# A change to a kernel

A Trainium2 kernel in Tile. Each change is traced through the code before it is run; then its result is given, and at the end why.

## The inputs

From the reference program:

~~~python
D_MODEL = 1024
BATCH = 1
SEQ = 512
DEPTH = 2
BLOCK = 128
EPS = 1e-6
NEG = -1e30
MLA_HEADS = 8
MLA_Q_RANK = 256
MLA_KV_RANK = 128
MLA_NOPE = 64
MLA_ROPE = 32
MLA_V = 64
MLA_WIDTH = MLA_HEADS * MLA_V
ROPE_THETA = 10000.0
SWA_HEADS = 8
SWA_KV_HEADS = 2
SWA_GROUP = SWA_HEADS // SWA_KV_HEADS
SWA_HEAD_DIM = 64
SWA_WINDOW = 128
SWA_WIDTH = SWA_HEADS * SWA_HEAD_DIM
SWA_KV_WIDTH = SWA_KV_HEADS * SWA_HEAD_DIM
DIFF_HEADS = 4
DIFF_HEAD_DIM = 64
DIFF_WIDTH = DIFF_HEADS * 2 * DIFF_HEAD_DIM
REL_BUCKETS = 32
REL_MAX_DIST = 128
REL_HEADS = SWA_HEADS + DIFF_HEADS
N_BRANCH = 3
IN_SPLITS = (MLA_Q_RANK, MLA_KV_RANK, MLA_ROPE, MLA_WIDTH,
             SWA_WIDTH, SWA_KV_WIDTH, SWA_KV_WIDTH, SWA_WIDTH,
             DIFF_WIDTH, DIFF_WIDTH, DIFF_WIDTH, DIFF_WIDTH,
             N_BRANCH * D_MODEL)
IN_COLS = sum(IN_SPLITS)
kernel_name = "hybrid_mla_swa_diff_encoder"
_drawn_inputs = setup_inputs
def setup_inputs(seed: int = 0) -> dict:
    key = jax.random.key(seed)
    ks = jax.random.split(key, 24)
    D, L = D_MODEL, DEPTH
    nrm = jax.random.normal
    f32 = jnp.float32
    return {
        "x": nrm(ks[0], (BATCH, SEQ, D), f32),
        "c": nrm(ks[1], (BATCH, D), f32),
        "w_ada": nrm(ks[2], (L, D, 3 * D), f32) * (0.5 * D ** -0.5),
        "b_ada": nrm(ks[3], (L, 3 * D), f32) * 0.01,
        "g_pre": 1.0 + 0.1 * nrm(ks[4], (L, D), f32),
        "g_post": 1.0 + 0.1 * nrm(ks[5], (L, D), f32),
        "w_in": nrm(ks[6], (L, D, IN_COLS), f32) * D ** -0.5,
        "g_q": 1.0 + 0.1 * nrm(ks[7], (L, MLA_Q_RANK), f32),
        "w_uq": nrm(ks[8], (L, MLA_Q_RANK, MLA_HEADS * (MLA_NOPE + MLA_ROPE)), f32) * MLA_Q_RANK ** -0.5,
        "g_kv": 1.0 + 0.1 * nrm(ks[9], (L, MLA_KV_RANK), f32),
        "w_ukv": nrm(ks[10], (L, MLA_KV_RANK, MLA_HEADS * (MLA_NOPE + MLA_V)), f32) * MLA_KV_RANK ** -0.5,
        "sink": nrm(ks[11], (L, SWA_HEADS), f32) * 0.5,
        "lam_q1": nrm(ks[12], (L, DIFF_HEAD_DIM), f32) * 0.1,
        "lam_k1": nrm(ks[13], (L, DIFF_HEAD_DIM), f32) * 0.1,
        "lam_q2": nrm(ks[14], (L, DIFF_HEAD_DIM), f32) * 0.1,
        "lam_k2": nrm(ks[15], (L, DIFF_HEAD_DIM), f32) * 0.1,
        "g_sub": 1.0 + 0.1 * nrm(ks[16], (L, 2 * DIFF_HEAD_DIM), f32),
        "w_o_mla": nrm(ks[17], (L, MLA_WIDTH, D), f32) * MLA_WIDTH ** -0.5,
        "w_o_swa": nrm(ks[18], (L, SWA_WIDTH, D), f32) * SWA_WIDTH ** -0.5,
        "w_o_diff": nrm(ks[19], (L, DIFF_WIDTH, D), f32) * DIFF_WIDTH ** -0.5,
        "w_out": nrm(ks[20], (L, D, D), f32) * D ** -0.5,
        "rel_bias": nrm(ks[21], (REL_BUCKETS, REL_HEADS), f32) * 0.5,
    }
def setup_inputs(seed=0):
    import zlib
    import numpy as np
    out = dict(_drawn_inputs(seed))
    spreads = {}
    factors = {'b_ada': 3.018,
     'g_q': 8.0,
     'g_kv': 3.418,
     'sink': 32.763,
     'lam_q1': 3.156,
     'lam_k2': 13.18,
     'lam_q2': 2.846,
     'g_sub': 3.778,
     'rel_bias': 3.085}
    for name, (base, spread) in spreads.items():
        noise = np.random.default_rng([zlib.crc32(name.encode()), seed]).standard_normal(out[name].shape)
        drawn = base * np.exp(spread * noise) if base else spread * noise
        out[name] = __import__('jax').numpy.asarray(drawn.astype(out[name].dtype))
    for name, factor in factors.items():
        out[name] = (out[name] * factor).astype(out[name].dtype)
    return out
~~~

## The kernel

This version passes the check below. Parts that the changes do not touch are left out, as marked.

~~~python
import math
from contextlib import ExitStack, contextmanager, nullcontext
import numpy as np
import concourse.bass as bass
import concourse.tile as tile
from concourse import mybir
from concourse._compat import with_exitstack
from concourse.masks import make_identity
F32 = mybir.dt.float32
F32R = mybir.dt.float32r
AF = mybir.ActivationFunctionType
ALU = mybir.AluOpType
AX = mybir.AxisListType
P = 128
S = 512
D = 1024
KT = D // P
NT = S // P
DEPTH = 2
EPS = 1e-6
NEG = -1e30
C_MLA = 0
N_MLA = 416
C_ZA = 416
C_QB = 928
C_KB = 1440
C_VB = 1568
C_ZB = 1696
C_QC = 2208
C_KC = 2720
C_VC = 3232
C_ZC = 3744
C_G = 4256
PR_SHIFT = 0
PR_SCALE = 8
PR_GPRE = 16
PR_GQ = 48
PR_GKV = 52
PR_GSUB = 54
PR_ROWS = 56
PR_STEP = {PR_SHIFT: 32, PR_SCALE: 32, PR_GPRE: 8, PR_GQ: 2, PR_GKV: 1, PR_GSUB: 1}
@with_exitstack
def hybrid_kernel(ctx, tc, x, c, w_ada, b_ada, g_pre, g_post, w_in, g_q, w_uq, g_kv, w_ukv,
# ... lines 44 to 46 left out
    sb = ctx.enter_context(tc.tile_pool(name="sb", bufs=1))
    ps = ctx.enter_context(tc.tile_pool(name="ps", bufs=1, space=bass.MemoryType.PSUM))
    dr = ctx.enter_context(tc.tile_pool(name="dr", bufs=1, space=bass.MemoryType.DRAM))
    pe, act, dve, pool, sp = nc.tensor, nc.scalar, nc.vector, nc.gpsimd, nc.sync
    count = [0]
    BUFS = dict(wr=2, wh=3, wl=3, big=8, op=12, u=8, zz=4, o=4, p=2, pt=6, tf=2, ta=2, x5=2)
    def T(tag, shape, dt=F32, bufs=None):
        count[0] += 1
        return sb.tile(shape, dt, tag=tag, name=f"{tag}_{count[0]}",
                       bufs=bufs or BUFS.get(tag, 1))
    def stat(n):
        return T("st", [P, n], F32, 24)
    PB = dict(dn=2, pj=1, av=1, sc=2, tr=2)
    def Q(tag):
        count[0] += 1
        return ps.tile([P, S], F32, tag=tag, name=f"ps_{tag}_{count[0]}", bufs=PB[tag])
    def f(ap):
        return ap.bitcast(F32)
    def act_copy(out_, in_, scale=1.0):
        return act.activation(out=out_, in_=in_, func=AF.Copy, scale=scale)
    def sub(out_, a, b, eng=None):
        return (eng or dve).tensor_tensor(out=out_, in0=a, in1=b, op=ALU.subtract)
    def mm3(o, ah, al, bh, bl, start, stop):
        pe.matmul(o, ah, bh, start=start, stop=False)
        pe.matmul(o, ah, bl, start=False, stop=False)
        pe.matmul(o, al, bh, start=False, stop=stop)
    fence = []
    @contextmanager
    def behind(*ins):
        with ExitStack() as es:
            for i in ins or fence:
                es.enter_context(tc.issue_after(i.ins))
            yield
    units = []
    def wunit(parts, big=False):
        raw = T("wr", [P, 1024])
        h = T("big" if big else "wh", [P, 1024], F32R)
        lw = T("big" if big else "wl", [P, 1024], F32R)
        n = parts[-1][1]
        with tc.high_priority(offset=WOFF[0]):
            for lo, hi, src, shp in parts:
                dst = raw[:, lo:hi]
                if shp:
                    dst = dst.rearrange("p (a b) -> p a b", a=shp)
                units.append(sp.dma_start(out=dst, in_=src))
            with behind():
                act_copy(h[:, :n], raw[:, :n])
                sub(lw[:, :n], raw[:, :n], f(h[:, :n]))
        return h, lw
    WOFF = [100]
    mhalf = T("mhalf", [P, 8])
    epsc = T("epsc", [P, 1])
    cT = T("cT", [P, KT])
    cact = T("cact", [P, KT])
    amul = [T(f"amul{l}", [P, KT]) for l in range(DEPTH)]
    ashf = [T(f"ashf{l}", [P, KT]) for l in range(DEPTH)]
    lamc = T("lamc", [P, 2 * DEPTH])
    sinkt = T("sinkt", [P, 24])
    ident = T("ident", [P, P])
    make_identity(nc, ident)
    ones = T("ones", [P, P])
    dve.memset(ones, 1.0)
    onesr = T("onesr", [P, P], F32R)
    dve.tensor_copy(out=onesr, in_=ones)
    dve.memset(mhalf, -0.5)
    dve.memset(epsc, EPS)
    x1d = dr.tile([S, D], F32, tag="x1d", name="x1d")
    xin = [x, x1d]
    xout = [x1d, out]
    loads = []
    def mod_load(l, j, n, tags):
        tags = iter(tags)
        res = []
        for which in range(2):
            raws = [T(next(tags), [P, KT // n, n * P]) for _ in range(n)]
            for i, raw in enumerate(raws):
                loads.append(sp.dma_start(out=raw, in_=w_ada[l].rearrange("(p k) b -> p k b", k=KT)
                             [:, i * (KT // n):(i + 1) * (KT // n),
                              which * D + j * P:which * D + (j + n) * P]))
            res.append([raws[k * n // KT][:, k % (KT // n)] for k in range(KT)])
        return res
    xt0 = [T("big", [P, D]) for _ in range(NT)]
    sp.dma_start(out=cT, in_=c.rearrange("b (p k) -> p (b k)", k=KT))
    src0 = mod_load(0, 0, 1, ("wh", "wl"))
    prm = [T("tf", [P, P]) for _ in range(2)]
    sp.dma_start(out=prm[0][0:16, :], in_=b_ada[0, 0:2 * D].rearrange("(a b) -> a b", b=P))
    sp.dma_start(out=prm[0][16:32, :], in_=g_pre.rearrange("l (a b) -> (l a) b", b=P))
    for k, src, n in ((PR_GQ, g_q, 2), (PR_GKV, g_kv, 1), (PR_GSUB, g_sub, 1)):
        pool.dma_start(out=prm[1][k - 32:k - 32 + n * DEPTH, :],
                       in_=src.rearrange("l (a b) -> (l a) b", b=P))
    pool.dma_start(out=prm[1][0:16, :], in_=b_ada[1, 0:2 * D].rearrange("(a b) -> a b", b=P))
    for t in range(NT):
        sp.dma_start(out=xt0[t], in_=x[t * P:(t + 1) * P, :])
    prT = []
    for i, n in enumerate((32, PR_ROWS - 32)):
        prps = Q("tr")
        pe.transpose(prps[:, 0:n], prm[i][0:n, :], ident[0:n, 0:n])
        prT.append(T(f"prT{i}", [P, 32])[:, 0:n])
        dve.tensor_copy(out=prT[i], in_=prps[:, 0:n])
    def par(l, k, i=0, n=1):
        lo = k + l * PR_STEP[k] + i
        return prT[lo // 32][:, lo % 32:lo % 32 + n]
    th = stat(KT)
    act.activation(out=th, in_=cT, func=AF.Tanh, scale=0.5)
    dve.scalar_tensor_tensor(out=cact, in0=th, scalar=1.0, in1=cT, op0=ALU.add, op1=ALU.mult)
    dve.tensor_scalar(out=cact, in0=cact, scalar1=0.5, scalar2=None, op0=ALU.mult)
    stts, amuls, sums = [], [], []
    def mod_chunk(l, j, n, srcs, on_pe):
        pst = Q("tr")
        accs = []
        for which in range(2):
            src = srcs[which]
            if which in on_pe:
                for k in range(KT):
                    pe.matmul(pst[:, which * n:which * n + 1], src[k], cact[:, k:k + 1],
                              start=k == 0, stop=k == KT - 1)
                continue
            acc = T("o", [P, S])[:, 0:n * P]
            accs.append((which, src, acc))
        for k in range(KT):
            for which, src, acc in accs:
                with behind(*(stts if k < 4 else amuls)[-1:]) if stts else nullcontext():
                    if k == 0:
                        end = dve.tensor_scalar(out=acc, in0=src[0], scalar1=cact[:, 0:1],
                                                scalar2=None, op0=ALU.mult)
                    else:
                        end = dve.scalar_tensor_tensor(out=acc, in0=src[k],
                                                       scalar=cact[:, k:k + 1], in1=acc,
                                                       op0=ALU.mult, op1=ALU.add)
        stts.append(end)
        for which, src, acc in accs:
            for i in range(n):
                mm = pe.matmul(pst[:, which * n + i:which * n + i + 1],
                               acc[:, i * P:(i + 1) * P], ones[:, 0:1], start=True, stop=True)
        js = slice(j, j + n)
        dve.tensor_tensor(out=ashf[l][:, js], in0=pst[:, 0:n],
                          in1=par(l, PR_SHIFT, j, n), op=ALU.add)
        dve.scalar_tensor_tensor(out=amul[l][:, js], in0=pst[:, n:2 * n], scalar=1.0,
                                 in1=par(l, PR_SCALE, j, n),
                                 op0=ALU.add, op1=ALU.add)
        end = dve.tensor_tensor(out=amul[l][:, js], in0=amul[l][:, js],
                          in1=par(l, PR_GPRE, j, n), op=ALU.mult)
        sums.append(mm)
        amuls.append(end)
    def mod_rows(l, which):
        acc = T("big", [P, D])
        for k in range(KT):
            raw = T("wr", [P, 1024])
            sp.dma_start(out=raw, in_=w_ada[l].rearrange("(p k) b -> p k b", k=KT)
                         [:, k, which * D:(which + 1) * D])
            if k == 0:
                dve.tensor_scalar(out=acc, in0=raw, scalar1=cact[:, 0:1], scalar2=None,
                                  op0=ALU.mult)
            else:
                dve.scalar_tensor_tensor(out=acc, in0=raw, scalar=cact[:, k:k + 1], in1=acc,
                                         op0=ALU.mult, op1=ALU.add)
            yield acc
    def mod_late(l):
        for q in range(4):
            which, j = q // 2, 4 * (q % 2)
            acc = T("u" if q < 2 else "big", [P, S])
            for k in range(0, KT, 2):
                raw = T("wr", [P, 2, S])
                sp.dma_start(out=raw, in_=w_ada[l].rearrange("(p k) b -> p k b", k=KT)
                             [:, k:k + 2, q * S:(q + 1) * S])
                if k == 0:
                    dve.tensor_scalar(out=acc, in0=raw[:, 0], scalar1=cact[:, 0:1],
                                      scalar2=None, op0=ALU.mult)
                for i in range(k == 0, 2):
                    dve.scalar_tensor_tensor(out=acc, in0=raw[:, i],
                                             scalar=cact[:, k + i:k + i + 1], in1=acc,
                                             op0=ALU.mult, op1=ALU.add)
                yield
            pst = Q("dn")
            for i in range(4):
                pe.matmul(pst[:, i:i + 1], acc[:, i * P:(i + 1) * P], ones[:, 0:1],
                          start=True, stop=True)
            js = slice(j, j + 4)
            if which == 0:
                dve.tensor_tensor(out=ashf[l][:, js], in0=pst[:, 0:4],
                                  in1=par(l, PR_SHIFT, j, 4), op=ALU.add)
            else:
                dve.scalar_tensor_tensor(out=amul[l][:, js], in0=pst[:, 0:4], scalar=1.0,
                                         in1=par(l, PR_SCALE, j, 4),
                                         op0=ALU.add, op1=ALU.add)
                dve.tensor_tensor(out=amul[l][:, js], in0=amul[l][:, js],
                                  in1=par(l, PR_GPRE, j, 4), op=ALU.mult)
    bg = []
    gate_acc = [None]
    def background(l, late):
        yield from late
        for a in mod_rows(l, 2):
            yield
        gate_acc[0] = a
    def bg_step(n=1):
        for _ in range(n):
            if bg and next(bg[0], bg) is bg:
                bg.clear()
    def gate_rows(l):
        bg_step(100)
        acc = gate_acc[0]
        gg = []
        for hf in range(2):
            lo = hf * S
            g = T("x5", [P, 896])
            sp.dma_start(out=g[:, :S], in_=b_ada[l:l + 1, 2 * D + lo:2 * D + lo + S]
                         .broadcast_to([P, S]))
            gp = T("tf", [P, S])
            sp.dma_start(out=gp, in_=g_post[l:l + 1, lo:lo + S].broadcast_to([P, S]))
            pg = Q("sc")
            ah = T("pt", [P, S], F32R)
            al = T("pt", [P, S], F32R)
            act_copy(ah, acc[:, lo:lo + S])
            sub(al, acc[:, lo:lo + S], f(ah))
            pe.matmul(pg, onesr, ah, start=True, stop=False)
            pe.matmul(pg, onesr, al, start=False, stop=True)
            dve.tensor_tensor(out=g[:, :S], in0=pg, in1=g[:, :S], op=ALU.add)
            dve.tensor_tensor(out=g[:, :S], in0=g[:, :S], in1=gp, op=ALU.mult)
            gg.append(g[:, :S])
        return gg
    def rms_cols(ssq, n, cols):
        ms = stat(cols)
        rs = stat(cols)
        for i in range(cols):
            dve.tensor_scalar(out=ms[:, i:i + 1], in0=ssq[:, i:i + 1], scalar1=1.0 / n[i],
                              scalar2=EPS, op0=ALU.mult, op1=ALU.add)
        pool.tensor_tensor(out=rs, in0=ms, in1=mhalf[:, 0:cols], op=ALU.pow)
        return rs
    def rms_of(ms, eps):
        me, rs = stat(1), stat(1)
        dve.tensor_scalar(out=me, in0=ms, scalar1=eps, scalar2=None, op0=ALU.add)
        pool.tensor_tensor(out=rs, in0=me, in1=mhalf[:, 0:1], op=ALU.pow)
        return rs
    def normed(xt):
        xn = T("big", [P, D])
        ms = stat(1)
        act.activation(out=xn, in_=xt, func=AF.Square, scale=D ** -0.5, accum_out=ms)
        rs = rms_of(ms, EPS)
        dve.tensor_scalar(out=xn, in0=xt, scalar1=rs[:, 0:1], scalar2=None, op0=ALU.mult)
        return xn
    def new_hT():
        return T("hTh", [P, KT, S], F32R), T("hTl", [P, KT, S], F32R)
    ZK = 3
    AT = {0: (0,), 1: (1,), 2: (2,), 4: (3,)}
    CH = [(1, 1, ("wh", "wl"), (1,)),
          (2, 2, ("wh", "wl", "big", "big"), ()), (4, 2, ("big",) * 4, ()),
          (6, 2, ("big",) * 4, ())]
    def layer0_input():
        hh, hl = new_hT()
        mod_chunk(0, 0, 1, src0, ())
        xn = [normed(xt0[t]) for t in range(NT)]
        trs = [Q(g) for g in ("sc", "sc", "pj", "av", "dn", "dn", "tr", "tr")]
        for t in range(NT):
            for j in range(KT):
                pe.transpose(trs[j][:, t * P:(t + 1) * P], xn[t][:, j * P:(j + 1) * P], ident)
        xT = [T("op", [P, S]) for _ in range(KT)]
        for j in range(1, KT):
            act_copy(xT[j], trs[j])
        acc = acc4(True)
        zp = [Q("dn"), Q("dn"), Q("tr")]
        ws = mla_in_weights(0)
        for j in range(KT):
            w = next(ws)
            zr = T("tf", [P, S])[:, 0:ZK * P]
            zh = T("pt", [P, S], F32R)
            zl = T("pt", [P, S], F32R)
            sp.dma_start(out=zr, in_=w_in[0][j * P:(j + 1) * P, C_ZA:C_ZA + ZK * P])
            act_copy(zh[:, 0:ZK * P], zr)
            sub(zl[:, 0:ZK * P], zr, f(zh[:, 0:ZK * P]), pool)
            for i in AT.get(j, ()):
                mod_chunk(0, *CH[i][0:2], mod_load(0, *CH[i][0:3]), CH[i][3])
            act.activation(out=xT[j], in_=xT[j] if j else trs[0], func=AF.Identity,
                           scale=amul[0][:, j:j + 1], bias=ashf[0][:, j:j + 1])
            act_copy(hh[:, j], xT[j])
            sub(hl[:, j], xT[j], f(hh[:, j]))
            mla_in_step(acc, w, j, hh, hl)
            with behind(sums[-1]) if j == 1 else nullcontext():
                for i in range(ZK):
                    cs_ = slice(i * P, (i + 1) * P)
                    mm3(zp[i], zh[:, cs_], zl[:, cs_], hh[:, j], hl[:, j], j == 0, j == KT - 1)
        return hh, hl, acc, [silu_of(T("zz", [P, S]), z) for z in zp]
    def boundary_tok(l, t, xt, hh, hl):
        xn = normed(xt)
        for hf in range(2):
            tr = Q("tr")
            hx = T("ta", [P, 4, P])
            for k in range(4):
                j = hf * 4 + k
                pe.transpose(tr[:, k * P:(k + 1) * P], xn[:, j * P:(j + 1) * P], ident)
            for k in range(4):
                j = hf * 4 + k
                if hf == 0:
                    dve.tensor_scalar(out=hx[:, k], in0=tr[:, k * P:(k + 1) * P],
                                      scalar1=amul[l][:, j:j + 1], scalar2=ashf[l][:, j:j + 1],
                                      op0=ALU.mult, op1=ALU.add)
                else:
                    act.activation(out=hx[:, k], in_=tr[:, k * P:(k + 1) * P], func=AF.Identity,
                                   scale=amul[l][:, j:j + 1], bias=ashf[l][:, j:j + 1])
            dh = hh[:, hf * 4:hf * 4 + 4, t * P:(t + 1) * P]
            dl = hl[:, hf * 4:hf * 4 + 4, t * P:(t + 1) * P]
            ia = act_copy(dh, hx)
            iv = sub(dl, hx, f(dh))
        return ia, iv
    rq = T("rq", [P, S])
    rk = T("rk", [P, NT, 64])
    lam_neg = []
    gsub = []
    bias_s = []
    bias_d = []
    def setup_small():
        sp.dma_start(out=rk, in_=rope_k.rearrange("(t p) c -> p t c", p=P))
        sp.dma_start(out=rq, in_=rope_q)
        sp.dma_start(out=sinkt[:, 0:DEPTH * 8], in_=sink.rearrange("(o l) h -> o (l h)", o=1).broadcast_to([P, DEPTH * 8]))
        for l in range(DEPTH):
            li = 0.8 - 0.6 * math.exp(-0.3 * l)
            lt = T("tf", [P, 4, 64])
            for i, src in enumerate((lam_q1, lam_k1, lam_q2, lam_k2)):
                sp.dma_start(out=lt[:, i], in_=src[l:l + 1, :].broadcast_to([P, 64]))
            e = stat(2)
            for i in range(2):
                dve.tensor_tensor(out=lt[:, 2 * i], in0=lt[:, 2 * i], in1=lt[:, 2 * i + 1],
                                  op=ALU.mult)
                dve.tensor_reduce(out=e[:, i:i + 1], in_=lt[:, 2 * i], axis=AX.X, op=ALU.add)
            act.activation(out=e, in_=e, func=AF.Exp)
            nl = lamc[:, 2 * l:2 * l + 1]
            dve.tensor_scalar(out=nl, in0=e[:, 1:2], scalar1=e[:, 0:1], scalar2=-li,
                              op0=ALU.subtract, op1=ALU.add)
            lam_neg.append(nl)
            gs = lamc[:, 2 * l + 1:2 * l + 2]
            dve.tensor_scalar(out=gs, in0=par(l, PR_GSUB), scalar1=0.5 * (1.0 - li), scalar2=None,
                              op0=ALU.mult)
            gsub.append(gs)
    def setup_bias():
        oh = T("wr", [P, 1024])
        sp.dma_start(out=oh[0:33, 0:1023], in_=onehot)
        rb = T("rb", [P, 12])
        sp.dma_start(out=rb[0:32, :], in_=rel_bias)
        dve.memset(rb[32:33, 0:8], 1.0)
        dve.memset(rb[32:33, 8:12], 0.0)
        bt = T("wr", [P, 1024])
        for lo, hi in ((0, 512), (512, 1023)):
            pb = Q("dn")
            pe.matmul(pb[0:12, 0:hi - lo], rb[0:33, :], oh[0:33, lo:hi], start=True, stop=True)
            dve.tensor_copy(out=bt[0:12, lo:hi], in_=pb[0:12, 0:hi - lo])
        bd = dr.tile([12, 1024], F32, tag="bd", name="bd")
        sp.dma_start(out=bd[:, 0:1023], in_=bt[0:12, 0:1023])
        for h in range(8):
            at = yield
            d2 = dr.tile([P, 512], F32, tag=f"bs{h}", name=f"bs{h}")
            with behind(at):
                sp.dma_start(out=d2[:, 0:511], in_=bd[h:h + 1, 256:767].broadcast_to([P, 511]))
            bias_s.append(d2)
        for h in range(4):
            at = yield
            d2 = dr.tile([P, 1024], F32, tag=f"bq{h}", name=f"bq{h}")
            with behind(at):
                sp.dma_start(out=d2[:, 0:1023], in_=bd[8 + h:9 + h, 0:1023].broadcast_to([P, 1023]))
            bias_d.append(d2)
    def skewed(d2, pitch, n):
        a = d2[0:1, :]
        return bass.AP(tensor=a.tensor, offset=a.offset + 127, ap=[[pitch, P], [1, n]])
    def softmax_tail(p_, s_, n):
        rr = stat(n)
        dve.reciprocal(out=rr, in_=s_)
        return rr
    def proj_T(l, col, hh, hl):
        wh, wl = wunit([(0, 1024, w_in[l][:, col:col + P].rearrange("(k p) c -> p k c", p=P), KT)])
        acc = Q("dn")
        for k in range(KT):
            mm3(acc, wh[:, k * P:(k + 1) * P], wl[:, k * P:(k + 1) * P], hh[:, k], hl[:, k],
                k == 0, k == KT - 1)
        return acc
    def silu_z(l, col, hh, hl):
        zz = T("zz", [P, S])
        z = proj_T(l, col, hh, hl)
        return silu_of(zz, z)
    def silu_of(zz, z):
        act.activation(out=zz, in_=z, func=AF.Tanh, scale=0.5)
        dve.scalar_tensor_tensor(out=zz, in0=zz, scalar=1.0, in1=z, op0=ALU.add, op1=ALU.mult)
        return zz
    def split_u(o):
        uh = T("u", [P, S], F32R)
        ul = T("u", [P, S], F32R)
        act_copy(uh, o)
        sub(ul, o, f(uh))
        return uh, ul
    def gate_tanh(l, b, j, hh, hl):
        g = proj_T(l, C_G + b * D + j * P, hh, hl)
        t = T("tf", [P, S])
        act.activation(out=t, in_=g, func=AF.Tanh, scale=0.5)
        return t
    early = {}
    NB_EARLY = 6
    NC_LATE = 3
    FN = 1
    MPOS = (5, 6, 7, 8, 9, 10, 11, 12)
    ZBS = 1
    def gates_early(l, hh, hl, some):
        for j in range(NB_EARLY):
            d = dr.tile([P, S], F32, tag=f"gb{l}_{j}", name=f"gb{l}_{j}", bufs=1)
            early[l, 1, j] = d
            t = gate_tanh(l, 1, j, hh, hl)
            act.dma_start(out=d, in_=t)
            some(j)
        for j in range(NC_LATE, KT):
            d = dr.tile([P, S], F32, tag=f"gc{l}_{j}", name=f"gc{l}_{j}", bufs=1)
            early[l, 2, j] = d
            t = gate_tanh(l, 2, j, hh, hl)
            act.dma_start(out=d, in_=t)
            some(8 + j)
    def gates_late(l, hh, hl):
        t4 = T("p", [P, 4, S])
        for j in range(4):
            if (l, 2, j) in early:
                sp.dma_start(out=t4[:, j], in_=early[l, 2, j])
            else:
                g = proj_T(l, C_G + 2 * D + j * P, hh, hl)
                act.activation(out=t4[:, j], in_=g, func=AF.Tanh, scale=0.5)
        return t4
    def merge_steps(l, b, w_o, u, hh, hl, m, res, t4=None):
        last = b == 2
        for j in range(KT):
            if b < 2:
                bg_step()
            if last:
                if j == 4:
                    t4 = T("p", [P, 4, S])
                    for i in range(4):
                        sp.dma_start(out=t4[:, i], in_=early[l, 2, 4 + i])
                t = t4[:, j % 4]
            elif (l, b, j) in early:
                t = T("tf", [P, S])
                sp.dma_start(out=t, in_=early[l, b, j])
            else:
                t = gate_tanh(l, b, j, hh, hl)
            if j % 2 == 0:
                wh, wl = wunit([(0, 1024, w_o[l][:, j * P:(j + 2) * P]
                                 .rearrange("(k p) c -> p k c", p=P), 4)])
            if b == 0 and j % 2 == 0:
                m.append(T("big", [P, 2, S]))
            if last:
                mh = T("op", [P, S], F32R)
                ml = T("op" if j < 4 else "pt", [P, S], F32R)
            o = Q("dn")
            for k in range(4):
                lo = k * 256 + (j % 2) * P
                mm3(o, wh[:, lo:lo + P], wl[:, lo:lo + P], u[k][0], u[k][1], k == 0, k == 3)
            if b == 0:
                dve.scalar_tensor_tensor(out=m[j // 2][:, j % 2], in0=t, scalar=1.0, in1=o,
                                         op0=ALU.add, op1=ALU.mult)
            else:
                mj = m[j // 2][:, j % 2]
                dve.scalar_tensor_tensor(out=t, in0=t, scalar=1.0, in1=o,
                                         op0=ALU.add, op1=ALU.mult)
                if last:
                    pool.tensor_tensor(out=t, in0=t, in1=mj, op=ALU.add)
                    act_copy(mh, t, 0.5)
                    dve.scalar_tensor_tensor(out=ml, in0=t, scalar=0.5, in1=f(mh),
                                             op0=ALU.mult, op1=ALU.subtract)
                    res.append((mh, ml))
                else:
                    dve.tensor_tensor(out=mj, in0=mj, in1=t, op=ALU.add)
            yield
    def merge(*args, t4=None):
        res = []
        for _ in merge_steps(*args, res, t4):
            pass
        return res
    def mla_in_weights(l):
        wts = []
        for k in range(0, KT, 2):
            raw = T("wr", [P, 1024])
            rv = raw[:, :2 * N_MLA].rearrange("p (k c) -> p k c", k=2)
            sp.dma_start(out=rv, in_=w_in[l][k * P:(k + 2) * P, C_MLA:C_MLA + N_MLA]
                         .rearrange("(k p) c -> p k c", p=P))
            if k % 4 == 0:
                lt = T("p", [P, 4, S], F32R)
            for i in range(2):
                h = T("u", [P, S], F32R)
                lw = lt[:, k % 4 + i]
                act_copy(h[:, :N_MLA], rv[:, i])
                sub(lw[:, :N_MLA], rv[:, i], f(h[:, :N_MLA]), pool if l == 0 else dve)
                wts.append((h, lw))
            yield wts[k]
            yield wts[k + 1]
    def acc4(first):
        return [Q("sc" if first else "dn") for _ in range(2)] + [Q("pj"), Q("av")]
    def mla_in_step(acc, w, k, hh, hl):
        for t in range(NT):
            mm3(acc[t][:, :N_MLA], hh[:, k, t * P:(t + 1) * P], hl[:, k, t * P:(t + 1) * P],
                w[0][:, :N_MLA], w[1][:, :N_MLA], k == 0, k == KT - 1)
    def mla_inputs(l, acc, rest):
        cl = [T("big", [P, 2, S], F32R) for _ in range(3)]
        kp = T("kp", [P, S], F32R)
        for t in range(NT):
            a = acc[t]
            cn = T('ta' if t < 2 else 'pt', [P, S])
            ssq = stat(2)
            act.activation(out=cn[:, 0:256], in_=a[:, 0:256], func=AF.Square,
                           accum_out=ssq[:, 0:1])
            act.activation(out=cn[:, 256:384], in_=a[:, 256:384], func=AF.Square,
                           accum_out=ssq[:, 1:2])
            rs = rms_cols(ssq, [256, 128], 2)
            act_copy(cn[:, 0:256], a[:, 0:256], rs[:, 0:1])
            act_copy(cn[:, 256:384], a[:, 256:384], rs[:, 1:2])
            ro = T("ro", [P, 96], F32, 2)
            dve.tensor_tensor(out=ro[:, 0:32], in0=a[:, 384:416], in1=rk[:, t, 0:32], op=ALU.mult)
            dve.tensor_tensor(out=ro[:, 32:48], in0=a[:, 400:416], in1=rk[:, t, 32:48],
                              op=ALU.mult)
            dve.tensor_tensor(out=ro[:, 48:64], in0=a[:, 384:400], in1=rk[:, t, 48:64],
                              op=ALU.mult)
            for i in range(2):
                dve.tensor_tensor(out=cn[:, 384 + 32 * i:416 + 32 * i], in0=ro[:, 0:32],
                                  in1=ro[:, 32:64], op=ALU.add)
            tr = Q("tr")
            for i in range(3):
                pe.transpose(tr[:, i * P:(i + 1) * P], cn[:, i * P:(i + 1) * P], ident)
            ins = pe.transpose(tr[0:64, 384:512], cn[:, 384:448], ident)
            if rest:
                rest(t, ins)
            ts_ = slice(t * P, (t + 1) * P)
            for i in range(3):
                act_copy(cl[i][:, 0, ts_], tr[:, i * P:(i + 1) * P])
                sub(cl[i][:, 1, ts_], tr[:, i * P:(i + 1) * P], f(cl[i][:, 0, ts_]))
            act_copy(kp[0:64, ts_], tr[0:64, 384:512])
            sub(kp[64:128, ts_], tr[0:64, 384:512], f(kp[0:64, ts_]))
        return cl, kp
    def mla_v(l, cl):
# ... lines 575 to 585 left out
        for t in range(NT):
            a = Q("sc")
            ts_ = slice(t * P, (t + 1) * P)
            mm3(a, cl[2][:, 0, ts_], cl[2][:, 1, ts_], h[:, 0:512], h[:, 512:1024], True, True)
            vt = T("big", [P, 8, P], F32R)
            av = a.rearrange("p (h b) -> p h b", h=8)
            act_copy(vt[:, :, 0:64], av)
# ... lines 593 to 595 left out
    def mla_pair_weights(l, p, tag="pt"):
        raw = T(tag, [P, S])
        qraw = raw[:, 0:384].rearrange("p (k c) -> p k c", k=2)
        kraw = T(tag, [P, S])[:, 0:256]
        with behind(loads[-2]) if l == 0 else nullcontext():
            sp.dma_start(out=qraw, in_=w_uq[l][:, p * 192:(p + 1) * 192]
                         .rearrange("(k p) c -> p k c", p=P))
# ... lines 603 to 623 left out
    def pipelined(first, second, n):
        prev = first(0)
        for i in range(n):
            nxt = first(i + 1) if i + 1 < n else None
            second(i, prev)
            prev = nxt
    def transposed_block(blocks):
        tr = Q("tr")
        for i, b in enumerate(blocks):
            pe.transpose(tr[:, i * P:(i + 1) * P], b, ident)
        ph = T("pt", [P, S], F32R)
        pl = T("pt", [P, S], F32R)
        act_copy(ph, tr)
        sub(pl, tr, f(ph))
        return ph, pl
    def av_step(av, v, ph, pl, first, last):
        if not last:
            pe.matmul(av, v, ph, start=first, stop=False)
            pe.matmul(av[0:64], v[:, 0:64], pl, start=False, stop=False)
        else:
            pe.matmul(av[0:64], v[:, 0:64], pl, start=False, stop=False)
            pe.matmul(av, v, ph, start=False, stop=True)
# ... lines 646 to 648 left out
        def weights(p):
            if p < 4 and p not in wts:
                wts[p] = mla_pair_weights(l, p)
# ... lines 652 to 701 left out
        def second(h, pr):
            i = h % 2
            op = o_all[h // 2]
            av = Q("av")
            for kb in range(NT):
                ph, pl = transposed_block([pr[:, t, kb * P:(kb + 1) * P] for t in range(NT)])
                av_step(av, v[kb][:, h], ph, pl, kb == 0, kb == NT - 1)
            ol = T("ta", [P, S])
            act_copy(ol[0:64], av[64:128])
            dve.tensor_tensor(out=op[i * 64:(i + 1) * 64], in0=av[0:64], in1=ol[0:64], op=ALU.add)
# ... lines 712 to 715 left out
    def gate_u(o, zz):
        dve.scalar_tensor_tensor(out=o, in0=o, scalar=0.5, in1=zz, op0=ALU.mult, op1=ALU.mult)
        return split_u(o)
    def stack_q(l, col, hh, hl):
        qq = [T("op", [P, S], F32R) for _ in range(2)]
        src = proj_T(l, col, hh, hl)
        for i in range(2):
            q = qq[i]
            hi = slice(i * 64, i * 64 + 64)
            lo = slice(64 - i * 64, 128 - i * 64)
            act_copy(q[hi], src[hi], 0.125)
            dve.scalar_tensor_tensor(out=q[lo], in0=src[hi], scalar=0.125, in1=f(q[hi]),
                                     op0=ALU.mult, op1=ALU.subtract)
        return qq
    def stack_k(src, i, kh):
        hi = slice(i * 64, i * 64 + 64)
        lo = slice(64 - i * 64, 128 - i * 64)
        act_copy(kh[hi], src[hi])
        dve.tensor_copy(out=kh[lo], in_=f(kh[hi]))
        return kh
    def v_transposed(vp):
        vf = T("tf", [P, S])
        act_copy(vf, vp)
        tr = Q("pj")
        for t in range(NT):
            pe.transpose(tr[:, t * P:(t + 1) * P], vf[:, t * P:(t + 1) * P], ident)
        return tr
    def swa_kv(l, hh, hl):
        ts = [T("op", [P, S], F32R) for _ in range(4)]
        ka = proj_T(l, C_KB, hh, hl)
        kk = []
        for g in range(2):
            kh = stack_k(ka, g, ts[2 * g])
            kl = ts[2 * g + 1]
            hi = slice(g * 64, g * 64 + 64)
            lo = slice(64 - g * 64, 128 - g * 64)
            sub(kl[hi], ka[hi], f(kh[hi]))
            dve.tensor_copy(out=kl[lo], in_=f(kl[hi]))
            kk.append((kh, kl))
        vt = T("big", [P, 8, P], F32R)
        tr = v_transposed(proj_T(l, C_VB, hh, hl))
        src = tr.rearrange("p (t b) -> p t b", b=64)
        act_copy(vt[:, :, 0:64], src)
        sub(vt[:, :, 64:128], src, f(vt[:, :, 0:64]))
        return kk, vt
    def swa_q(l, hh, hl, some):
        qs = []
        for i in range(4):
            some(16 + i)
            qs += stack_q(l, C_QB + i * P, hh, hl)
        return qs
# ... lines 767 to 827 left out
    def diff_qkv(l, hd, hh, hl):
# ... lines 829 to 836 left out
        for i in range(2):
# ... lines 838 to 840 left out
            dve.tensor_copy(out=kl[i][lo], in_=f(kl[i][hi]))
        vt = T("big", [P, 2, S], F32R)
        tr = v_transposed(proj_T(l, C_VC + hd * P, hh, hl))
        act_copy(vt[:, 0], tr)
# ... lines 845 to 891 left out
            pe.matmul(sq_ps, onesr, sql, start=False, stop=True)
            rs = T("ta", [P, S])
            act.activation(out=rs, in_=sq_ps, func=AF.Ln, scale=1.0 / P, bias=epsc)
            act.activation(out=rs, in_=rs, func=AF.Exp, scale=-0.5)
            o = T("o", [P, S])
            dve.scalar_tensor_tensor(out=o, in0=av, scalar=gsub[l], in1=rs, op0=ALU.mult,
                                     op1=ALU.mult)
            dve.tensor_tensor(out=o, in0=o, in1=zc[hd], op=ALU.mult)
            o_all.append(split_u(o))
        zc = {}
        for hd in range(2):
            ops[hd] = diff_qkv(l, hd, hh, hl)
        with tc.high_priority(offset=20):
            pr = first(0)
        for hd in range(4):
            zc[hd] = silu_z(l, C_ZC + hd * P, hh, hl)
            fill(FN)
            if hd + 1 < 4:
                with tc.high_priority(offset=20):
                    nxt = first(hd + 1)
            with tc.high_priority(offset=20):
                second(hd, pr)
            pr = nxt
            if hd + 2 < 4:
                ops[hd + 2] = diff_qkv(l, hd + 2, hh, hl)
        return o_all
    def out_half(l, hf, mm):
        us = [wunit([(0, 1024, w_out[l][k * 256:(k + 1) * 256, hf * S:(hf + 1) * S]
                      .rearrange("(k p) c -> p k c", p=P), 2)], hf == 1 and k < 2) for k in range(4)]
        return us
    def out_phase(l, mm, gg, nhh, nhl):
        us = out_half(l, 0, mm)
        acc = acc4(True)
        for k in range(KT):
            wh, wl = us[k // 2]
            cs_ = slice((k % 2) * S, (k % 2) * S + S)
            for t in range(NT):
                ts_ = slice(t * P, (t + 1) * P)
                mm3(acc[t], mm[k][0][:, ts_], mm[k][1][:, ts_], wh[:, cs_], wl[:, cs_],
                    k == 0, k == KT - 1)
        ys = []
        for t in range(NT):
            y = T("zz", [P, S])
            ms = stat(2)
            jk = T("tf", [P, S])
            act.activation(out=jk, in_=acc[t], func=AF.Square, scale=D ** -0.5,
                           accum_out=ms[:, 0:1])
            dve.tensor_scalar(out=ms[:, 0:1], in0=ms[:, 0:1], scalar1=EPS, scalar2=None,
                              op0=ALU.add)
            dve.tensor_tensor(out=y, in0=acc[t], in1=gg[0], op=ALU.mult)
            ys.append((y, ms))
        us = out_half(l, 1, mm)
        ws = list(mla_in_weights(l + 1)) if nhh is not None else None
        for t in range(NT):
            ts_ = slice(t * P, (t + 1) * P)
            y, ms = ys[t]
            xt = T("big", [P, D])
            sp.dma_start(out=xt, in_=xin[l][t * P:(t + 1) * P, :])
            a = Q("dn")
            for k in range(KT):
                wh, wl = us[k // 2]
                cs_ = slice((k % 2) * S, (k % 2) * S + S)
                mm3(a, mm[k][0][:, ts_], mm[k][1][:, ts_], wh[:, cs_], wl[:, cs_],
                    k == 0, k == KT - 1)
            jk = T("tf", [P, S])
            act.activation(out=jk, in_=a, func=AF.Square, scale=D ** -0.5,
                           accum_out=ms[:, 1:2])
            rs = rms_of(ms[:, 1:2], ms[:, 0:1])
            jk = T("tf", [P, S])
            dve.tensor_tensor(out=jk, in0=a, in1=gg[1], op=ALU.mult)
            for hf, yh in enumerate((y, jk)):
                xh = xt[:, hf * S:(hf + 1) * S]
                dve.scalar_tensor_tensor(out=xh, in0=yh, scalar=rs, in1=xh, op0=ALU.mult,
                                         op1=ALU.add)
                sp.dma_start(out=xout[l][t * P:(t + 1) * P, hf * S:(hf + 1) * S], in_=xh)
            if nhh is not None:
                ends = boundary_tok(l + 1, t, xt, nhh, nhl)
                if t == NT - 1:
                    fence[:] = ends
        return ws
    ZR = (1, 3, 5, 6, 8)
    def rest_of_layer(l, hh, hl, acc, za):
        rest = None
        if l == 0:
            fence[:] = [amuls[-1]]
            wh, wl = wunit([(0, 1024, w_in[l][:, C_ZA + 3 * P:C_ZA + 4 * P]
                             .rearrange("(k p) c -> p k c", p=P), KT)])
            z3 = Q("dn")
            def part(lo, hi):
                for k in range(lo, hi):
                    mm3(z3, wh[:, k * P:(k + 1) * P], wl[:, k * P:(k + 1) * P], hh[:, k],
                        hl[:, k], k == 0, k == KT - 1)
            def rest(t, ins):
                with behind(ins):
                    part(*ZR[t:t + 2])
                if t == NT - 1:
                    za.append(silu_of(T("zz", [P, S]), z3))
            part(0, ZR[0])
        else:
            za = za + [silu_z(l, C_ZA + i * P, hh, hl) for i in range(4)]
        if l == 0:
            fence[:] = [amuls[2]]
        wts = {0: mla_pair_weights(l, 0, "ta")}
        cl, kp = mla_inputs(l, acc, rest)
        v = mla_v(l, cl)
        if l == 0:
            fence.clear()
        oa = mla_attention(l, cl, kp, v, wts)
        tables = [setup_bias()] if l == 0 else []
        for t in tables:
            next(t)
        WOFF[0] = 4000
        fence.clear()
        late = mod_late(l + 1) if l + 1 < DEPTH else iter(())
        spread = [8]
        def table():
            if tables:
                try:
                    tables[0].send(units[-1])
                except StopIteration:
                    tables.clear()
        def some(at):
            table()
            if at in MPOS and spread[0] > 0:
                spread[0] -= 1
                next(late, None)
        gates_early(l, hh, hl, some)
        WOFF[0] = 2000
        kk, vb = swa_kv(l, hh, hl)
        qs = swa_q(l, hh, hl, some)
        while spread[0] > 0:
            some(MPOS[0])
        for _ in range(12):
            table()
        ua = [gate_u(oa[i], za[i]) for i in range(4)]
        m = []
        ob = swa_attention(l, qs, kk, vb)
        bg[:] = [background(l, late)]
        zb = []
        for i in range(4):
            zb.append(silu_z(l, C_ZB + i * P, hh, hl))
            bg_step(ZBS)
        ub = [gate_u(ob[i], zb[i]) for i in range(4)]
        merge(l, 0, w_o_mla, ua, hh, hl, m)
        mb = merge_steps(l, 1, w_o_swa, ub, hh, hl, m, None)
        od = diff_attention(l, hh, hl, lambda n: [next(mb) for _ in range(n)])
        for _ in mb:
            pass
        t4 = gates_late(l, hh, hl)
        gg = gate_rows(l)
        return merge(l, 2, w_o_diff, od, hh, hl, m, t4=t4), gg
    hh, hl, acc, za = layer0_input()
    with behind(loads[-1]):
        setup_small()
    for l in range(DEPTH):
        if l > 0:
            acc = acc4(True)
            for k, w in enumerate(ws):
                mla_in_step(acc, w, k, hh, hl)
            za = []
        mm, gg = rest_of_layer(l, hh, hl, acc, za)
        hh, hl = new_hT() if l + 1 < DEPTH else (None, None)
        ws = out_phase(l, mm, gg, hh, hl)
_INS = ['x', 'c', 'w_ada', 'b_ada', 'g_pre', 'g_post', 'w_in', 'g_q', 'w_uq', 'g_kv', 'w_ukv',
        'sink', 'lam_q1', 'lam_k1', 'lam_q2', 'lam_k2', 'g_sub', 'w_o_mla', 'w_o_swa', 'w_o_diff',
        'w_out', 'rel_bias']
def _bucket(rel):
    n = abs(rel)
    if n < 8:
        b = n
    else:
        b = 8 + sum(n >= e for e in (12, 16, 23, 32, 46, 64, 91))
    return b + (16 if rel > 0 else 0)
def _constants():
    inv = np.float32(10000.0) ** (-np.arange(0, 32, 2, dtype=np.float32) / np.float32(32))
    ang = np.arange(S, dtype=np.float32)[:, None] * inv[None, :]
    cos, sin = np.cos(ang), np.sin(ang)
    rk = np.concatenate([cos, cos, -sin, sin], axis=1).astype(np.float32)
    scale = np.float32(96.0 ** -0.5)
    rq = np.ones((P, S), np.float32)
    rq[64:80] = cos.T
    rq[80:96] = cos.T
    rq[96:112] = -sin.T
    rq[112:128] = sin.T
    rq = (rq * scale).astype(np.float32)
    oh = np.zeros((33, 1023), np.float32)
    for i in range(1023):
        rel = i - 511
        oh[_bucket(rel), i] = 1.0
        if abs(rel) > 128:
            oh[32, i] = NEG
    return rq, rk, oh
def kernel(**inputs):
    import concourse.bacc as _bacc
    from concourse.bass_utils import run_bass_kernel_spmd as _run
    nc = _bacc.Bacc("TRN2", target_bir_lowering=False, num_devices=1)
    arrays, args = {}, []
    def add(name, a):
        a = np.ascontiguousarray(a)
        arrays[f"in_{name}"] = a
        args.append(nc.dram_tensor(f"in_{name}", a.shape, mybir.dt.from_np(a.dtype),
                                   kind="ExternalInput").ap())
    for name in _INS:
        a = np.asarray(inputs[name])
        add(name, a[0] if name == 'x' else a)
    for name, a in zip(('rope_q', 'rope_k', 'onehot'), _constants()):
        add(name, a)
    o = nc.dram_tensor("out_x", (S, D), F32, kind="ExternalOutput").ap()
    args.append(o)
    with tile.TileContext(nc, schedule_with_timeline_sim=True) as tc:
        hybrid_kernel(tc, *args)
    res = _run(nc, [arrays], core_ids=[0])
    return res.results[0]["out_x"].reshape(1, S, D)
~~~

## The check

Each version is built for the chip and then run in the instruction-level simulator with its race detector on. The run must end, and the outputs must be finite and agree with the reference within bounds. A version can fail by a data race, a semaphore race, a deadlock, NaN or inf, wrong values, a read of memory that it has not written, or a refusal by the build. The simulator fills memory that was never written with NaN and refuses most reads of bytes that still belong to an earlier tile. Tile gives a tile its slot at its first write; tiles of one tag take their slots in the order in which the code first writes them, while other ready work may be reordered; a deadlock over slots is found when the kernel is built. The race detector takes semaphore waits and drains, with what follows from them, as order. Queue order serves between TensorE's matmuls and transposes, except in the row-tile case below; on another engine it does not order a compute instruction's write after an earlier compute instruction's read, whatever the distance. It also counts as data races, when nothing orders them, two engines on one PSUM bank and 32-partition quadrant, reads included; two matmuls from different row tiles of one tiling mode into one bank and quadrant; and two Pool instructions in which different Q7 cores both read or both write the same 16 partitions, the cores being counted from each operand's start partition. A wait on an engine's compute instruction covers its earlier compute instructions. Most reads of SBUF or PSUM bytes last written under another tensor's name are refused, padding included.

## Change 1, to the kernel above

~~~diff
--- before.py
+++ after.py
@@ -204,7 +204,7 @@
     def mod_late(l):
         for q in range(4):
             which, j = q // 2, 4 * (q % 2)
-            acc = T("u" if q < 2 else "big", [P, S])
+            acc = T("big", [P, S])
             for k in range(0, KT, 2):
                 raw = T("wr", [P, 2, S])
                 sp.dma_start(out=raw, in_=w_ada[l].rearrange("(p k) b -> p k b", k=KT)
@@ -439,7 +439,7 @@
     NB_EARLY = 6
     NC_LATE = 3
     FN = 1
-    MPOS = (5, 6, 7, 8, 9, 10, 11, 12)
+    MPOS = ()
     ZBS = 1
     def gates_early(l, hh, hl, some):
         for j in range(NB_EARLY):
@@ -1019,8 +1019,6 @@
         WOFF[0] = 2000
         kk, vb = swa_kv(l, hh, hl)
         qs = swa_q(l, hh, hl, some)
-        while spread[0] > 0:
-            some(MPOS[0])
         for _ in range(12):
             table()
         ua = [gate_u(oa[i], za[i]) for i in range(4)]
~~~

### Trace

1. The hunks, in order.
   - Hunk 1: in `mod_late`, `acc` for q = 0 and 1 moves from tag `u` (8 slots) to `big` (8 slots). Shape [P, S] F32 is unchanged; q = 2 and 3 were already `big`.
   - Hunk 2: `MPOS` becomes the empty tuple, so `some(at)` no longer advances `late`.
   - Hunk 3: the loop `while spread[0] > 0: some(MPOS[0])` goes. No shape, index or constant table changes.

2. Does anything still evaluate `MPOS[0]` or spin on `spread`? `at in MPOS` is False for every `at`, so `spread[0]` stays 8. The only loop on it is removed, and no printed line indexes the tuple.

3. `some` also calls `table()`, which writes the bias DRAM tiles. `setup_bias` needs one `next(t)` and then 12 sends. `gates_early` calls `some` for j = 0..5 (6) and 3..7 (5), and `swa_q` 4 times: 15 calls, followed by `for _ in range(12): table()`. The twelfth send raises StopIteration and clears `tables`. All 8 `bias_s` and 4 `bias_d` exist before `swa_attention`. The removed loop was not needed for them.

4. Is `late` still run to its end before its results are read? `mod_late(1)` yields 4 × 4 = 16 times; `background` adds 8 from `mod_rows`, 24 in all. Printed steps: `bg_step(ZBS)` four times, merge 0 eight times, `mb` eight times, 20 in all. Then `gate_rows` opens with `bg_step(100)`, which takes whatever remains (by the printed steps, 4), so `gate_acc[0] = a` is reached before `acc = gate_acc[0]`. Any hidden `bg_step` only advances this sooner. `ashf[1]` and `amul[1]` are first read in `boundary_tok`, inside `out_phase`, after that. All 8 columns are written: j = 0 and 4 for each `which`.

5. Positions of the accumulators:
   - steps 1–4 (`zb` loop): q0.
   - step 5 (merge 0, j = 0): q0's four matmuls into `Q("dn")`, then q1 first written.
   - step 9 (j = 4): q1 summed, q2 first written; steps 10–12 continue q2.
   - step 13 (in `diff_attention`): q2 summed, q3 begins.
   - step 17 (first fill in `diff_attention`): q3 summed, the `mod_rows` accumulator begins.

6. Can `big` exceed 8 slots in code order? In merge 0 there are at most m[0..3] plus one accumulator, 5. At the start of `diff_attention`, `vt` of heads 0 and 1 join: 7. At step 13, q2's sums are written before q3's first write, so one accumulator replaces another. `diff_qkv(l, hd + 2...)` follows `second(hd, pr)`, so one `vt` replaces another. Before the change the `mod_rows` accumulator began at merge 0's j = 4 and stayed live through all of this, so the same one slot was occupied then. Parts of `diff_qkv` and `diff_attention` are left out and are not guessed at. The one-accumulator footprint there stays as it was.

7. Could a slot wait close a circle through `dn` or `wr`? `pst` is written and read before the same `mb` step allocates `o`. `bg_step` comes first in the iteration, so no tile of that step is held. `o` needs a `dn` slot at the same place anyway, so `dn` (2) has no higher peak. Each `raw` in `wr` (2) is freed by DVE operations written directly after it. For `dn` and `wr`, code order is therefore a feasible slot order.

8. Tag `u` only loses tiles. Formerly q1's accumulator was still unsummed when `ua` took 8 `u` slots; now `ua` has the tag to itself. That pressure drops away.

9. Operands: `acc` is wholly written by `tensor_scalar` at k = 0 over [P, S], and all later reads stay within it, so no old `big` bytes are seen. The four matmuls into `pst` are each a complete `start=True, stop=True` on its own column. As the Trainium skill's PSUM page says, `first_mm` clears bits and not data, so the earlier columns survive.

10. Ordering: every moved access is to a Tile tile, whose semaphores are generated. The `behind(at)` edges use `units`, which `mod_late` does not touch. No new manual edge arises.

11. Weighing: nothing found fails. The riskiest new access is q3's first write to `big` inside `diff_attention`, with m[0..3] live. It is closed by q2's matmuls standing just before it in `mod_late`. The modulation work simply moves later and still ends before `acc = gate_acc[0]`. The forecast is a pass, with the hidden parts of `diff_attention` as the remaining doubt.

Verdict before the run: it passes the check (chance of passing: 92 in 100).

### Result

The version passed the check. It also gave the right result on a Trainium2 chip.

## Why change 1 passed

A near version deadlocked:

~~~text
DeadlockException: Deadlock detected!
Tile wr_726_3174 (needed by I-3177, InstDMACopy from kernel.py::91) is waiting for a slot of tag 'wr' of pool 'sb' (bufs=2); all of that tag's slots are held by wr_718_3131, wr_724_3169.
Tile u_717_3130 (needed by I-3133, InstTensorScalarPtr from kernel.py::213) is waiting for a slot of tag 'u' of pool 'sb' (bufs=8); all of that tag's slots are held by u_533_2437, u_534_2438, u_535_2442, u_536_2443, u_537_2447, u_538_2448, u_539_2452, u_540_2453.
Tile x5_986_4428 (needed by I-4429, InstDMACopy from kernel.py::853) is waiting for a slot of tag 'x5' of pool 'sb' (bufs=2); all of that tag's slots are held by x5_863_3945, x5_904_4092.
[cut]
~~~

From that version to this one:

~~~diff
--- before.py
+++ after.py
@@ -205,5 +205,5 @@
         for q in range(4):
             which, j = q // 2, 4 * (q % 2)
-            acc = T("u" if q < 2 else "big", [P, S])
+            acc = T("big", [P, S])
             for k in range(0, KT, 2):
                 raw = T("wr", [P, 2, S])
@@ -440,5 +440,5 @@
     NC_LATE = 3
     FN = 1
-    MPOS = (5, 6, 7, 8, 9, 10, 11, 12)
+    MPOS = ()
     ZBS = 1
     def gates_early(l, hh, hl, some):
~~~

The place most likely to break is the slot of `mod_late`'s accumulator, because `MPOS = ()` moves its first writes behind `ua`. `ua` fills all 8 `u` slots, and only `merge(l, 0, ...)`, written after the `zb` loop, reads and frees them. `acc = T("big", [P, S])` keeps the accumulator out of that tag. While that accumulator lives, the count in `big` stays at 7 or below by the printed lines.

The near version kept `T("u" if q < 2 else "big", ...)` and the eight `MPOS` values, of which only 5, 11 and 12 are ever passed to `some`. So q0 got three steps early, its fourth at i = 0 of the `zb` loop, and q1 began at i = 1. The message fits that: `u_717` waits while `u_533` to `u_540` hold the tag; eight `u` tiles numbered in a row are what the four `split_u` calls of `ua` make. The raw tiles `wr_718` and `wr_724` feed the blocked accumulator and hold both `wr` slots, so `wr_726`, the next `silu_z` weight, waits. The merge that would free `u` lies behind it.

The deciding rule is the stated slot rule, confirmed by the message: a tile takes its slot at first write, in code order within a tag. The tag change is what breaks the circle. With `u` kept, an empty `MPOS` would only put q0 in q1's place (not run).

The trace in hindsight. Steps 5 to 8 decided it: they place q0 in the `zb` loop and q1 at merge 0's j = 0, bound `big` at 7, and note that `ua` now has `u` to itself. Recounted: 15 `some` calls, 12 sends, 24 yields, 20 printed steps before `bg_step(100)`. Step 8 speaks only of pressure dropping and does not say that a later q0 left in `u` would close a circle with `wr`. Step 6 left the omitted parts of `diff_qkv` and `diff_attention` open; the completed build settles that no slot circle arises there, and the correct chip result bears the version out as well.

To carry over. When background work is moved later in a Tile kernel, check whether its accumulator's tag is by then fully held by tiles whose readers come later in code, and whether its waiting input tiles hold slots that those readers' path needs.
